# A change to a kernel

A Trainium2 kernel in raw Bass. Each change is traced through the code before it is run; then its result is given, and at the end why.

## The inputs

From the reference program:

~~~python
D_MODEL = 1024
BATCH = 1
SEQ = 256
DEPTH = 1
MEM_LEN = 256
HEAD_DIM = 64
N_HEADS = D_MODEL // HEAD_DIM
N_KV_GROUPS = 4
HEADS_PER_GROUP = N_HEADS // N_KV_GROUPS
CMP_BLOCK = 32
CMP_STRIDE = 16
SEL_BLOCK = 64
SEL_TOP_N = 16
WINDOW = 512
Q_BLOCK = 128
SEL_Q_CHUNK = 16
CONV_CH = D_MODEL
CONV_WIDTH = 31
X_HEADS = 4
X_HEAD_DIM = D_MODEL // X_HEADS
D_FF = int(math.ceil(8 * D_MODEL / 3 / 256)) * 256
REL_BUCKETS = 32
REL_MAX_DIST = 128
EPS = 1e-6
SPLIT_SIZES = (
    2 * CONV_CH,
    N_HEADS * HEAD_DIM,
    N_KV_GROUPS * HEAD_DIM,
    N_KV_GROUPS * HEAD_DIM,
    N_KV_GROUPS * HEAD_DIM,
    N_KV_GROUPS * HEAD_DIM,
    N_KV_GROUPS * HEAD_DIM,
    N_KV_GROUPS * HEAD_DIM,
    3 * N_HEADS,
    D_MODEL,
    D_MODEL,
)
N_IN = sum(SPLIT_SIZES)
SPLIT_POINTS = tuple(int(v) for v in np.cumsum(SPLIT_SIZES)[:-1])
D_MIX = D_MODEL
D_A = D_MIX // 2
D_B = D_MIX - D_A
A_GROUPS = 8
A_GROUP_DIM = D_A // A_GROUPS
CHUNK = 128
B_HEADS = 8
N_KEYS = 128
def setup_inputs(seed=0):
    out = dict(first_inputs(seed))
    for name, value in second_inputs(seed + 1).items():
        if name != "x":
            out[name + "_2"] = value
    return out
def setup_inputs(seed=0):
    import zlib
    import numpy as np
    out = dict(_drawn_inputs(seed))
    spreads = {}
    factors = {'norm_mix_g': 3.104,
     'conv_ln_g': 2.726,
     'norm_x_g': 6.649,
     'ln_v_g_2': 10.55,
     'ln_v_b_2': 9.861,
     'b_spatial_2': 10.412,
     'out_norm_a_g_2': 10.774,
     'out_norm_b_g_2': 10.305,
     'norm2_g_2': 9.936,
     'final_norm_g_2': 8.178,
     'conv_dw_b': 3.234,
     'conv_ln_b': 4.726,
     'norm_ffn_g': 4.305}
    for name, (base, spread) in spreads.items():
        noise = np.random.default_rng([zlib.crc32(name.encode()), seed]).standard_normal(out[name].shape)
        drawn = base * np.exp(spread * noise) if base else spread * noise
        out[name] = __import__('jax').numpy.asarray(drawn.astype(out[name].dtype))
    for name, factor in factors.items():
        out[name] = (out[name] * factor).astype(out[name].dtype)
    return out
~~~

## The kernel

This version passes the check below. Parts that the changes do not touch are left out, as marked.

~~~python
from contextlib import ExitStack
import math
import numpy as np
import concourse.bass as bass
from concourse import mybir
F32 = mybir.dt.float32
F32R = mybir.dt.float32r
U32 = mybir.dt.uint32
ALU = mybir.AluOpType
ACT = mybir.ActivationFunctionType
AX = mybir.AxisListType.X
P = 128
S = 256
TT = S // P
D = 1024
KC = D // P
RING = 4
# ... lines 18 to 20 left out
G, R, HD = 4, 4, 64
NH = G * R
CONV_W = 31
CMP_BLOCK, CMP_STRIDE = 32, 16
NCMP = (S - CMP_BLOCK) // CMP_STRIDE + 1
XH, XHD = 4, 256
FC = 22
# ... lines 28 to 37 stand in the diff
    UNITS += _n
(G_MIX, G_X, G_FFN, G_FINAL, G_NORM1, G_NORM2, CONV_B, CONV_LNG, CONV_LNB, G_OUT2) = range(10)
def build(nc, stream, xT_d, memT_d, cols_d, dw_d, onehot_d, relb_d, pos_d, w1_d, w2_d, ident_d, iota_d,
          lnv_d, rope_d, wsT_d, bs_d, lc_d, skT_d, fg_d, out_d):
    ctx = ExitStack()
    with ctx:
        def sb(name, shape, dt=F32):
            return ctx.enter_context(nc.sbuf_tensor(name, shape, dt))
        def sem(name):
            return ctx.enter_context(nc.semaphore(name))
# ... lines 48 to 52 left out
        h_hi = sb("hidden_hi", [P, 2, S], F32R)
        h_lo = sb("hidden_lo", [P, 2, S], F32R)
        arena = sb("arena", [P, P * S])
        ident = sb("ident", [P, P])
# ... lines 57 to 60 left out
        routeT = sb("routeT", [P, 3, S])
        hot = sb("onehots", [P, 2, 2, 2, P])
# ... lines 63 to 66 left out
        def at(offset, *dims):
            n = int(np.prod(dims))
            v = arena[:, offset:offset + n]
            if len(dims) == 2:
                v = v.rearrange("p (a b) -> p a b", a=dims[0])
            elif len(dims) == 3:
                v = v.rearrange("p (a b c) -> p a b c", a=dims[0], b=dims[1])
            elif len(dims) == 4:
                v = v.rearrange("p (a b c d) -> p a b c d", a=dims[0], b=dims[1], c=dims[2])
            return v
        xT = at(0, KC, S)
# ... lines 78 to 113 left out
        stat = at(13448, 32)
        qk2T = at(13824, 2, 4, S)
        lc = at(15872, TT, S)
        mix = at(16384, 2, TT, 512)
        tmpA = at(18432, TT, 512)
# ... lines 119 to 141 stand in the diff
        fsq = at(2048, TT, D)
        fg = at(4096, D)
        bank = [ctx.enter_context(nc.psum_tensor(f"bank{b}", [P, 512], F32)) for b in range(8)]
        bias_d = nc.dram_tensor("bias_rows", [NH, P, 512], F32, kind="Internal")
# ... lines 146 to 148 left out
        unit_done = sem("unit_done")
        bank_free = [sem(f"bank_free{b}") for b in range(8)]
        act_seq, dve_seq, pool_seq = sem("act_seq"), sem("dve_seq"), sem("pool_seq")
        consts_in, const2_in, lnv_in = sem("consts_in"), sem("const2_in"), sem("lnv_in")
# ... lines 153 to 203 left out
        sk_s = sem("sk_s")
        routed = sem("routed")
        route_t = sem("route_t")
        c_exp = sem("c_exp")
        c_sub = sem("c_sub")
        hot_ready = sem("hot_ready")
        wall_ps = sem("wall_ps")
        prod_e = sem("prod_e")
        ehid_hi = sem("ehid_hi")
        ehid_ready = sem("ehid_ready")
        fin_copy = sem("fin_copy")
        fin_out = sem("fin_out")
        fg_in = sem("fg_in")
        stored = sem("stored")
        U = FIRST
        (O_MIX, O_MEM, O_CONV, O_Y, O_X, O_XO, O_FFN, O_2, O_MIX2, O_PEER) = range(10)
        FIRST_USE = [U[n] for n in ("uconv", "xk", "pw", "wout", "xq", "xo", "ffn", "ua", "wout2", "wq2")]
        FROM_PSUM = (O_XO, O_MIX2)
        READY = [KC * (k + 1 - sum(f < k for f in FROM_PSUM)) for k in range(10)]
        uses, filled, base = [0] * 8, {}, {}
        def emptied(eng, name):
            b, n = filled[name]
            eng.wait_ge(bank_free[b], n)
        block = ctx.enter_context(nc.Block())
        @block.sync
        def _(sp):
            def load(u, slot, guarded):
                if guarded:
                    sp.wait_ge(lo_ready, u - RING + 1)
                src = stream[u] if isinstance(u, int) else stream[bass.ds(u, 1)].rearrange("a p n -> p (a n)")
# ... lines 234 to 247 left out
        def _(pe):
            def take(b, name=None):
                if uses[b]:
                    pe.wait_ge(bank_free[b], uses[b])
                uses[b] += 1
                if name is not None:
                    filled[name] = (b, uses[b])
            def drained(*banks):
                for b in banks:
                    pe.wait_ge(bank_free[b], uses[b])
# ... lines 258 to 263 left out
            def project_cols(u, b, name=None):
                s = u % RING
                unit(u)
                take(b, name)
                for c in range(KC):
                    c0 = slice(c * P, (c + 1) * P)
                    m = three(bank[b][:, 0:S], w_hi[:, s, c0], w_lo[:, s, c0], a_hi[:, c, :], a_lo[:, c, :],
                              c == 0, c == KC - 1)
                m.then_inc(unit_done, 1)
            def project_rows(u0, b, name):
                for t in range(TT):
                    take(b + t, (name, t))
                for j in range(4):
                    s = (u0 + j) % RING
                    unit(u0 + j)
                    for k in range(2):
                        c = 2 * j + k
                        n0 = slice(k * 512, (k + 1) * 512)
# ... lines 282 to 287 left out
                    m.then_inc(unit_done, 1)
            def operand(k):
                if k in FROM_PSUM:
                    drained(4, 5, 6, 7)
                else:
                    pe.wait_ge(opnd_ready, READY[k])
# ... lines 294 to 305 left out
            cj = 0
# ... lines 307 to 313 left out
            for t in range(TT):
                t0 = slice(t * P, (t + 1) * P)
                take(2 + t, ("gates", t))
                for c in range(KC):
                    n0 = slice(c * P, c * P + 3 * NH)
# ... lines 319 to 322 left out
            m.then_inc(unit_done, 1)
# ... lines 324 to 335 left out
            drained(0)
            take(2, "kcmp")
            pe.matmul(bank[2][:, 0:2 * NCMP], w2[:, 0, :], cmid[:, 0, :], start=True, stop=True).then_inc(cmp_o, 1)
            drained(1)
# ... lines 340 to 428 left out
            for h in range(XH):
# ... lines 430 to 439 left out
                drained(2 + s)
# ... lines 441 to 454 left out
            for b in range(4):
                take(b, ("ffn", b))
                for k in range(2):
                    pe.matmul(bank[b][:, k * S:(k + 1) * S], ident[:], xT[:, 2 * b + k, :], start=k == 0, stop=False,
                              skip_group_check=True)
            operand(O_FFN)
            def ffn_up(u, slot, b, free):
# ... lines 462 to 468 left out
                m.then_inc(unit_done, 1)
            def ffn_down(u, slot, f, par, last=False):
# ... lines 471 to 476 left out
                m.then_inc(unit_done, 1)
            u0 = U["ffn"]
# ... lines 479 to 502 left out
            pe.wait_ge(const2_in, 64)
# ... lines 504 to 519 left out
            drained(0, 1, 6, 7)
# ... lines 521 to 528 left out
            for h in range(H2):
# ... lines 530 to 534 left out
                for kt in range(2):
                    for t in range(TT):
                        m = pe.transpose(bank[2 + s][:, kt * S + t * P:kt * S + (t + 1) * P],
                                         prob2[:, s, t * S + kt * P:t * S + (kt + 1) * P], ident[:])
                m.then_inc(p2t, 1)
                drained(2 + s)
                take(4 + s, ("o2", h))
# ... lines 542 to 547 left out
            for c in range(KC):
                b = 4 + cj % 4
                cj += 1
                take(b, ("mixT", c))
                for t in range(TT):
                    m = pe.transpose(bank[b][:, t * P:(t + 1) * P], mix[:, c // 4, t, (c % 4) * P:(c % 4 + 1) * P], ident[:])
                m.then_inc(mix_t, 1)
            operand(O_MIX2)
            for n in range(8):
# ... lines 557 to 609 stand in the diff
                for c in range(KC):
                    c0 = slice(c * P, (c + 1) * P)
# ... lines 612 to 617 stand in the diff
                for t in range(TT):
                    t0 = slice(t * P, (t + 1) * P)
                    for half in range(2):
                        n0 = slice(half * 512, (half + 1) * 512)
                        o = bank[2 * t + half][:, :]
                        pe.matmul(o, h_hi[:, par, t0], w_hi[:, slot, n0], start=False, stop=False, skip_group_check=True)
# ... lines 624 to 644 stand in the diff
            pool.dma_start(ident[:], ident_d).then_inc(consts_in, 16)
            pool.dma_start(cols[:], cols_d).then_inc(consts_in, 16)
            pool.dma_start(onehot[0:32], onehot_d).then_inc(onehot_in, 16)
            pool.dma_start(relb[0:32], relb_d).then_inc(onehot_in, 16)
# ... lines 649 to 655 left out
            for kv in range(2):
                for half in range(2):
                    r = slice(half * HD, (half + 1) * HD)
# ... lines 659 to 661 left out
            emptied(pool, "brow")
# ... lines 663 to 668 left out
            for h in range(NH):
                pool.dma_start(bias[:, h, :], bass.AP(bias_d, h * P * 512 + P - 1, [[511, P], [1, 384]])).then_inc(bias_in, 16)
            for hh in range(NH):
# ... lines 672 to 674 left out
                for b in range(3):
                    for t in range(TT):
                        n0, n1 = [(0, P), (P, 384)][t] if b < 2 else (t * NCMP, (t + 1) * NCMP)
                        v = prob[:, s, 384 * b + n0:384 * b + n1]
                        ins = pool.tensor_scalar(v, v, rinv[:, s, 2 * b + t:2 * b + t + 1], 1.0, ALU.mult, ALU.mult)
                ins.then_inc(scaled, 1)
            for h in range(XH):
                pool.wait_ge(xs_rinv, h + 1)
                emptied(pool, ("xs", h))
                for t in range(TT):
                    v = xprob[:, h % 2, t * S:(t + 1) * S]
                    ins = pool.tensor_scalar(v, v, rinv[:, h % 2, t:t + 1], 1.0, ALU.mult, ALU.mult)
                ins.then_inc(xs_scaled, 1)
            pool.wait_ge(norm_sum, 3)
            for dst, src in ((wsT, wsT_d), (rope, rope_d), (bs, bs_d), (lc, lc_d)):
                pool.dma_start(dst, src).then_inc(const2_in, 16)
# ... lines 691 to 693 left out
            pool.dma_start(skT, skT_d).then_inc(const2_in, 16)
            pool.dma_start(iota, iota_d).then_inc(const2_in, 16)
# ... lines 696 to 698 left out
        def _(act):
            rounded, seq = [0], [0]
            def hi(u, slot):
                act.wait_ge(landed[slot], (u - slot) * (16 // RING) + 16)
                if not isinstance(u, int) or u >= RING:
                    act.wait_ge(unit_done, u - RING + 1)
                act.activation(w_hi[:, slot, :], raw[:, slot, :], ACT.Copy).then_inc(hi_ready, 1)
            def hi_to(n):
                for u in range(rounded[0], min(n, UNITS)):
                    hi(u, u % RING)
                rounded[0] = max(rounded[0], n)
            def after(ins):
                ins.then_inc(act_seq, 1)
                seq[0] += 1
                act.wait_ge(act_seq, seq[0])
            def from_unit(u):
                hi_to(u + RING)
                act.wait_ge(unit_done, u + 1)
            def copy_cols(name, n, dst, scale=1.0, func=ACT.Copy):
                from_unit(U[name] + n)
                b, _ = filled[(name, n)]
                act.activation(dst, bank[b][:, 0:S], func, scale=scale).then_inc(bank_free[b], 1)
            def copy_rows(name, first, dst, scale=1.0, func=ACT.Copy):
                from_unit(first + 3)
                for t in range(TT):
                    b, _ = filled[(name, t)]
# ... lines 725 to 730 left out
            def operand(k, source, ready, first=0, scale=None):
                hi_to(FIRST_USE[k] + RING - 1)
                act.wait_ge(unit_done, FIRST_USE[k]) if FIRST_USE[k] else None
                for c in range(KC):
                    ready(c)
                    act.activation(a_hi[:, c, :], source(c), ACT.Copy, scale=1.0 if scale is None else scale(c))\
                       .then_inc(opnd_hi, 1)
            def normed_operand(k, n):
                operand(k, lambda c: hf[:, c, :], lambda c: act.wait_ge(norm_out, KC * n + c + 1))
# ... lines 740 to 744 left out
            act.activation(brow[0:NH, 0:S], bank[2][0:NH, 0:S], ACT.Copy).then_inc(bank_free[2], 1)
# ... lines 746 to 749 left out
            for j in range(KC):
# ... lines 751 to 753 left out
                b, _ = filled[("uconv", 2 * j + 1)]
# ... lines 755 to 782 left out
            def nsa_exp(hh):
                s = hh % 2
                act.wait_ge(biased, hh + 1)
                for b in range(3):
                    for t in range(TT):
# ... lines 788 to 790 left out
                        ins = act.activation(v, v, ACT.Exp, bias=mx[:, s, k:k + 1], accum_out=sums[:, s, k:k + 1])
                ins.then_inc(exped, 1)
            nsa_exp(0)
            nsa_exp(1)
            for hh in range(NH):
# ... lines 796 to 798 left out
                act.activation(pT[:, hh % 2, 0, :], bank[2][:, 0:384], ACT.Copy).then_inc(bank_free[2], 1)
# ... lines 800 to 806 left out
            operand(O_CONV, lambda c: sq[:, c, :], lambda c: act.wait_ge(conv_act, c + 1))
            hi_to(U["wout"] + RING - 1)
            operand(O_Y, lambda c: hf[:, c, :], lambda c: act.wait_ge(y_ready, c + 1))
# ... lines 810 to 814 left out
            def x_exp(h):
# ... lines 816 to 819 left out
                for t in range(TT):
                    ins = act.activation(xprob[:, s, t * S:(t + 1) * S], bank[s][:, t * S:(t + 1) * S], ACT.Exp,
                                         bias=mx[:, s, t:t + 1], accum_out=sums[:, s, t:t + 1])
                ins.then_inc(bank_free[s], 1)
            hi_to(U["xo"] + RING - 1)
            x_exp(0)
            for h in range(XH):
# ... lines 827 to 832 left out
                act.activation(xpT[:, s, :], bank[2 + s][:, :], ACT.Copy).then_inc(bank_free[2 + s], 1)
                for k in range(2):
                    c = 2 * h + k
                    act.wait_ge(xo_done, c + 1)
                    b, _ = filled[("xo_in", c)]
                    act.activation(a_hi[:, c, :], bank[b][:, 0:S], ACT.Copy).then_inc(opnd_hi, 1)
# ... lines 839 to 841 left out
            u0 = U["ffn"]
            def ffn_act(u, k, par, f, n):
                b = 4 + 2 * par
                act.wait_ge(unit_done, u + 1)
                if f is not None:
                    act.wait_ge(hid_ready, f)
                act.activation(act2[:, par, :], bank[b][:, 0:S], ACT.Silu).then_inc(bank_free[b], 1)
            def ffn_hi(par, n, k):
                act.wait_ge(bank_free[5 + 2 * par], n)
                act.activation(h_hi[:, par, :], act2[:, par, :], ACT.Copy).then_inc(hid_hi, 1)
            n0 = base["ffn"]
# ... lines 853 to 856 left out
            with act.Fori(0, 5) as i:
                for k in range(4):
                    u, par = u0 + 2 + 3 * k, (k + 1) % 2
# ... lines 860 to 881 left out
            for n in range(2):
                for half in range(2):
                    act.wait_ge(qk_t, 2 * n + half + 1)
                    act.activation(qk2T[:, n, 2 * half:2 * half + 2, :].rearrange("p a b -> p (a b)"), bank[6 + half][:, :],
                                   ACT.Copy).then_inc(bank_free[6 + half], 1)
            def exp2(h):
                s = h % 2
                act.wait_ge(s2_biased, h + 1)
                for t in range(TT):
                    v = prob2[:, s, t * S:(t + 1) * S]
                    ins = act.activation(v, v, ACT.Exp, bias=mx[:, s, t:t + 1], accum_out=sums[:, s, t:t + 1])
                ins.then_inc(s2_exp, 1)
            exp2(0)
            for h in range(H2):
# ... lines 896 to 901 left out
                act.activation(pT2[:, s, :], bank[2 + s][:, :], ACT.Copy).then_inc(bank_free[2 + s], 1)
            row_std(stat[:, 4:8], TT + 1)
            for c in range(KC):
                act.wait_ge(mix_t, c + 1)
                b, _ = filled[("mixT", c)]
                act.activation(a_hi[:, c, :], bank[b][:, 0:S], ACT.Copy, scale=cols[:, G_OUT2, c:c + 1]).then_inc(opnd_hi, 1)
# ... lines 908 to 932 stand in the diff
                act.wait_ge(unit_done, u + 1)
                if n is not None:
                    act.wait_ge(ehid_ready, n)
                act.activation(act2[:, par, :], bank[4 + par][:, 0:S], ACT.Gelu_apprx_tanh).then_inc(bank_free[4 + par], 1)
# ... lines 937 to 956 stand in the diff
        def _(dve):
            split_done, seq = [0], [0]
            def lo(u, slot):
                dve.wait_ge(hi_ready, u + 1)
                dve.tensor_tensor(w_lo[:, slot, :], raw[:, slot, :], w_hi[:, slot, :].bitcast(F32), ALU.subtract)\
                   .then_inc(lo_ready, 1)
            def lo_to(n):
                for u in range(split_done[0], min(n, UNITS)):
                    lo(u, u % RING)
                split_done[0] = max(split_done[0], n)
            def after(ins):
                ins.then_inc(dve_seq, 1)
                seq[0] += 1
                dve.wait_ge(dve_seq, seq[0])
            def from_unit(u):
                lo_to(u + RING)
                dve.wait_ge(unit_done, u + 1)
            def squares(k, n):
                dve.tensor_tensor(sq, xT, xT, ALU.mult).then_inc(norm_sq, 1)
            def rstd(b_name):
                emptied(dve, b_name)
# ... lines 978 to 990 left out
            def residual(name):
                for j in range(KC):
                    from_unit(U[name] + j)
                    b, _ = filled[(name, j)]
                    dve.tensor_tensor(xT[:, j, :], bank[b][:, 0:S], xT[:, j, :], ALU.add).then_inc(bank_free[b], 1)
# ... lines 996 to 1006 left out
            for j in range(KC):
                from_unit(U["uconv"] + 2 * j + 1)
                emptied(dve, ("uconv", 2 * j + 1))
                b, _ = filled[("uconv", 2 * j)]
# ... lines 1011 to 1015 left out
            def tap(n):
                k, c = n // KC, n % KC
                v, w = vconv[:, c, k:k + S], dw[:, c, k:k + 1]
                if k == 0:
                    ins = dve.tensor_scalar(cacc[:, c, :], v, w, cols[:, CONV_B, c:c + 1], ALU.mult, ALU.add)
                else:
                    dve.wait_ge(taps, n - KC + 1)
                    ins = dve.scalar_tensor_tensor(cacc[:, c, :], v, w, cacc[:, c, :], ALU.mult, ALU.add)
                ins.then_inc(taps, 1)
            first, last = U["q"], U["pw"]
# ... lines 1026 to 1044 left out
            def nsa_bias(hh):
# ... lines 1046 to 1049 left out
                for b in range(2):
                    for t in range(TT):
                        n0, n1 = ((0, P), (P, 384))[t]
                        ins = dve.tensor_tensor_reduce(prob[:, s, 384 * b + n0:384 * b + n1], bank[b][:, n0:n1],
                                                       bias[:, hh, P:S] if t == 0 else bias[:, hh, 0:S], 1.0, MAX_FLOOR,
                                                       ALU.add, ALU.max, mx[:, s, 2 * b + t:2 * b + t + 1])
                    ins.then_inc(bank_free[b], 1)
                for t in range(TT):
                    j0 = CMP_BLOCK - 1 + P * (1 - t)
                    ins = dve.tensor_tensor_reduce(prob[:, s, 768 + t * NCMP:768 + (t + 1) * NCMP],
# ... lines 1060 to 1065 left out
                dve.tensor_scalar(mx[:, s, :], mx[:, s, :], -1.0, None, ALU.mult).then_inc(biased, 1)
            def nsa_scale(hh):
# ... lines 1068 to 1072 left out
                dve.tensor_tensor(r3, r3, gates[:, :, hh, :], ALU.mult).then_inc(scale_ready, 1)
            def nsa_gated(c):
                dve.wait_ge(attended, 2 * c + 2)
                b, _ = filled[("o", c)]
                dve.tensor_tensor(gatt[:, c, :], bank[b][:, 0:S], gatt[:, c, :], ALU.mult).then_inc(bank_free[b], 1)
# ... lines 1078 to 1152 left out
            def hidden_rest(par, hi_sem, ready, n):
                dve.wait_ge(hi_sem, n)
                dve.tensor_tensor(h_lo[:, par, :], act2[:, par, :], h_hi[:, par, :].bitcast(F32), ALU.subtract)\
                   .then_inc(ready, 1)
# ... lines 1157 to 1176 left out
            dve.wait_ge(unit_done, U["ua"])
            for b in range(4):
                dve.tensor_copy(xT[:, 2 * b:2 * b + 2, :].rearrange("p a b -> p (a b)"), bank[b][:, :]).then_inc(bank_free[b], 1)
# ... lines 1180 to 1188 left out
            dve.wait_ge(unit_done, U["va"] + 1)
            lo_to(U["q2"] + RING - 1)
            dve.wait_ge(const2_in, 64)
# ... lines 1192 to 1206 left out
            for n, (name, rows) in enumerate((("q2", q2), ("k2", k2))):
                for j in range(4):
                    lo_to(U[name] + j + RING)
                for t in range(TT):
# ... lines 1211 to 1215 left out
                    for k, dst in enumerate((tmpA, tmpB)):
                        ins = dve.tensor_tensor(dst[:, t, :].rearrange("p (a b) -> p a b", b=32), x3,
# ... lines 1218 to 1220 left out
                    ins = dve.tensor_tensor(xh[:, :, 1, :], ca[:, :, 1, :], sa[:, :, 0, :], ALU.add)
                    if t == 0:
                        after(ins)
                ins.then_inc(roped, 1)
# ... lines 1225 to 1227 left out
            for t in range(TT):
                emptied(dve, ("ua", t))
                dve.wait_ge(mixed, t + 1)
                for g in range(8):
                    g0 = slice(g * 64, (g + 1) * 64)
                    ins = dve.scalar_tensor_tensor(mix[:, 0, t, g0], bank[4 + t][:, g0], bs[:, g:g + 1], ua[:, t, g0],
                                                   ALU.add, ALU.mult)
                ins.then_inc(bank_free[4 + t], 1)
            def bias2(h):
# ... lines 1237 to 1240 left out
                for t in range(TT):
                    ins = dve.tensor_tensor_reduce(prob2[:, s, t * S:(t + 1) * S], bank[s][:, t * S:(t + 1) * S], lc[:, t, :],
                                                   1.0, -3e38, ALU.add, ALU.max, mx[:, s, t:t + 1])
                ins.then_inc(bank_free[s], 1)
                emptied(dve, ("s2", h))
                dve.tensor_scalar(mx[:, s, 0:TT], mx[:, s, 0:TT], -1.0, None, ALU.mult).then_inc(s2_biased, 1)
            bias2(0)
            for h in range(H2):
# ... lines 1249 to 1254 left out
                for t in range(TT):
                    ins = dve.tensor_scalar(mix[:, 1, t, h * HD2:(h + 1) * HD2], bank[4 + s][:, t * HD2:(t + 1) * HD2],
                                            rinv[:, s, t:t + 1], None, ALU.mult)
                ins.then_inc(bank_free[4 + s], 1)
            for t in range(TT):
                emptied(dve, ("mixed", t))
            for h in (H2 - 2, H2 - 1):
                emptied(dve, ("o2", h))
            for k in range(2):
                for t in range(TT):
                    after(dve.tensor_tensor_reduce(tmpA[:, 0, :], mix[:, k, t, :], mix[:, k, t, :], 1.0 / 512, 0.0, ALU.mult,
# ... lines 1266 to 1269 left out
            for k in range(2):
                for t in range(TT):
                    dve.tensor_scalar(mix[:, k, t, :], mix[:, k, t, :], stat[:, 4 + 2 * k + t:5 + 2 * k + t], None, ALU.mult)\
                       .then_inc(mix_ready, 1)
            for c in range(KC):
                dve.wait_ge(opnd_hi, KC * O_MIX2 + c + 1)
                b, _ = filled[("mixT", c)]
                dve.scalar_tensor_tensor(a_lo[:, c, :], bank[b][:, 0:S], cols[:, G_OUT2, c:c + 1], a_hi[:, c, :].bitcast(F32),
                                         ALU.mult, ALU.subtract).then_inc(bank_free[b], 1)
            residual("wout2")
# ... lines 1280 to 1287 stand in the diff
                after(dve.max(values[:, 0:8], x))
                dve.max_index(places[:, 0:8], values[:, 0:8], x)
# ... lines 1290 to 1304 stand in the diff
            flat = cidx.rearrange("p a b -> p (a b)")
            dve.tensor_scalar(cpart[:, 0, :], flat, 4, None, ALU.logical_shift_right)
            after(dve.tensor_scalar(cpart[:, 1, :], flat, TOPK - 1, None, ALU.bitwise_and))
# ... lines 1308 to 1318 stand in the diff
            after(dve.reciprocal(psm, psm))
            for t in range(TT):
                w3 = pick[:, 2, t, :].rearrange("p (h k) -> p h k", k=TOPK)
                dve.tensor_tensor(w3, w3, psm[:, t * PH:(t + 1) * PH].unsqueeze(2).to_broadcast([P, PH, TOPK]), ALU.mult)\
# ... lines 1323 to 1359 stand in the diff
                    after(dve.tensor_copy(fin[:, t, half * 512:(half + 1) * 512], bank[2 * t + half][:, :]))
            dve.tensor_tensor_reduce(fsq[:, 0, :], fin[:, 0, :], fin[:, 0, :], 1.0 / D, 0.0, ALU.mult, ALU.add, sums[:, 0, 0:1])\
               .then_inc(fin_copy, 1)
            dve.tensor_tensor_reduce(fsq[:, 1, :], fin[:, 1, :], fin[:, 1, :], 1.0 / D, 0.0, ALU.mult, ALU.add, sums[:, 0, 1:2])\
# ... lines 1364 to 1367 left out
            for t in range(TT):
                dve.scalar_tensor_tensor(fin[:, t, :], fin[:, t, :], sums[:, 0, t:t + 1], fg, ALU.mult, ALU.mult).then_inc(fin_out, 1)
# ... lines 1370 to 1381 left out
def kernel(**inputs):
# ... lines 1383 to 1396 left out
    ffn = [fa[0], fb[0]]
    for f in range(1, FC):
        ffn += [fa[f], fb[f], fd[f - 1]]
    ffn.append(fd[FC - 1])
# ... lines 1401 to 1408 stand in the diff
        c_units(glu), c_units(wq[:, feats]), c_units(wkc), c_units(wvc), c_units(wks), c_units(wkw),
        r_units(np.concatenate([wvs, wvw], axis=1)), c_units(gates), c_units(wgc[:, feats]), c_units(wga[:, feats]),
        c_units(xkv[:, :D]), r_units(xkv[:, D:D + 512]), r_units(xkv[:, D + 512:]),
        c_units(a["conv_pw_w"][0][:, feats]), c_units(a["w_out"][0][feats]), c_units(a["xq_w"][0]), c_units(a["xo_w"][0]),
        np.stack(ffn)] + [r_units(w2i[:, 512 * n:512 * (n + 1)]) for n in range(5)] + [
        c_units(a["w_out_2"][0]), c_units(a["w_query_2"][0]), np.stack(experts)])
# ... lines 1415 to 1427 left out
    host = {
# ... lines 1429 to 1431 left out
        "ident": np.eye(P, dtype=np.float32), "iota": np.tile(np.arange(P, dtype=np.float32), (P, 1)),
# ... lines 1433 to 1445 left out
~~~

## The check

Each version is built for the chip and then run in the instruction-level simulator with its race detector on. The run must end, and the outputs must be finite and agree with the reference within bounds. A version can fail by a data race, a semaphore race, a deadlock, NaN or inf, wrong values, a read of memory that it has not written, or a refusal by the build. The simulator fills memory that was never written with NaN and refuses most reads of bytes that still belong to an earlier tile.

## Change 1, to the kernel above

~~~diff
--- before.py
+++ after.py
@@ -28,10 +28,11 @@
 H2, HD2 = 8, 64
 PH, TOPK, NK = 8, 16, 128
 NEXP = 128
+EARLY = NEXP // 2
 STAGES = [("uconv", 16), ("q", 8), ("kc", 2), ("vc", 2), ("ks", 2), ("kw", 2), ("v", 4), ("gates", 1),
           ("gconv", 8), ("gattn", 8), ("xk", 8), ("xv", 8), ("pw", 8), ("wout", 8), ("xq", 8), ("xo", 8),
           ("ffn", 3 * FC), ("ua", 4), ("va", 4), ("q2", 4), ("k2", 4), ("v2", 4), ("wout2", 8),
-          ("wq2", 16), ("experts", 2 * NEXP)]
+          ("wq2", 2 * PH), ("expert_u", EARLY), ("expert_v", EARLY), ("experts", 2 * (NEXP - EARLY))]
 FIRST, UNITS = {}, 0
 for _name, _n in STAGES:
     FIRST[_name] = UNITS
@@ -119,23 +120,23 @@
         tmpB = at(19456, TT, 512)
         prob2 = at(20480, 2, 512)
         pT2 = at(21504, 2, 512)
-        skT = at(31488, 2, P)
-        qq = at(22528, 2 * PH, S)
-        sc = at(26624, TT, 2 * PH, NK)
-        rest = at(30720, 256)
-        cand = at(6144, TT * PH, TOPK, TOPK)
-        val = at(10240, TT, PH, 2, TOPK)
-        idx = at(10752, TT, PH, 2, TOPK).bitcast(U32)
-        idxf = at(11264, TT, PH, 2, TOPK)
-        cval = at(11776, TT * PH, TOPK)
-        cidx = at(12032, TT * PH, TOPK).bitcast(U32)
-        cpart = at(12288, 2, TT * PH * TOPK).bitcast(U32)
-        cpartf = at(12800, 2, TT * PH * TOPK)
-        pick = at(13824, 3, TT, PH * TOPK)
-        eq = at(15872, P, TOPK)
-        prod = at(17920, PH, TOPK, TOPK)
-        psm = at(19968, TT * PH)
-        iota = at(20224, P)
+        qq = at(16384, 2 * PH, S)
+        eq = at(16384, P, TOPK)
+        prod = at(18432, PH, TOPK, TOPK)
+        sc = at(20480, TT, 2 * PH, NK)
+        cand = at(20480, TT * PH, TOPK, TOPK)
+        rest = at(24576, 256)
+        val = at(24832, TT, PH, 2, TOPK)
+        idx = at(25344, TT, PH, 2, TOPK).bitcast(U32)
+        idxf = at(25856, TT, PH, 2, TOPK)
+        cval = at(26368, TT * PH, TOPK)
+        cidx = at(26624, TT * PH, TOPK).bitcast(U32)
+        cpart = at(26880, 2, TT * PH * TOPK).bitcast(U32)
+        cpartf = at(27392, 2, TT * PH * TOPK)
+        pick = at(27904, 3, TT, PH * TOPK)
+        psm = at(28672, TT * PH)
+        iota = at(28688, P)
+        skT = at(28816, 2, P)
         iota_k = sb("iota_k", [P, P], mybir.dt.bfloat16)
         wall = at(0, P, S)
         fin = at(0, TT, D)
@@ -557,53 +558,28 @@
                 project_cols(U["wout2"] + n, 4 + cj % 4, ("wout2", n))
                 cj += 1
             norm(5)
-            operand(O_PEER)
-            for n in range(16):
-                project_cols(U["wq2"] + n, 4 + cj % 4, ("wq2", n))
-                cj += 1
-            pe.wait_ge(const2_in, 96)
-            drained(4, 5, 6, 7)
-            for t in range(TT):
-                for n in range(4):
-                    b = n % 4
-                    take(b, ("sk", t, n))
-                    for j in range(4):
-                        hp = 4 * n + j
-                        m = pe.matmul(bank[b][:, j * NK:(j + 1) * NK], qq[:, hp, t * P:(t + 1) * P], skT[:, hp % 2, :],
-                                      start=True, stop=True)
-                    m.then_inc(sk_s, 1)
-            for t in range(TT):
-                pe.wait_ge(routed, t + 1)
-                take(4 + t, ("route", t))
-                for n in range(3):
-                    m = pe.transpose(bank[4 + t][:, n * P:(n + 1) * P], pick[:, n, t, :], ident[:])
-                m.then_inc(route_t, 1)
-            drained(4, 5)
             for t in range(TT):
                 for half in range(2):
                     b = 2 * t + half
                     take(b)
                     for j in range(4):
-                        m = pe.matmul(bank[b][:, j * P:(j + 1) * P], xT[:, 4 * half + j, t * P:(t + 1) * P], ident[:],
-                                      start=j == 0, stop=False, skip_group_check=True)
-                m.then_inc(wall_ps, 1)
-            for b in (4, 5):
-                uses[b] += 1
-            base["wall"] = uses[4:6]
-            with pe.Fori(0, S // 8) as i:
-                for q in range(2):
-                    pe.wait_ge(bank_free[4 + q], i + (uses[4 + q] - 1))
-                    for j in range(4):
-                        n = 4 * q + j
-                        pair, k = n // 2, n % 2
-                        if k == 0:
-                            pe.wait_ge(hot_ready, i * 4 + (pair + 1))
-                        m = pe.matmul(bank[4 + q][:, j * P:(j + 1) * P], hot[:, pair % 2, k, 1, :], hot[:, pair % 2, k, 0, :],
-                                      start=True, stop=True)
-                        if k == 1:
-                            m.then_inc(wall_ps, 1)
-            for b in (4, 5):
-                uses[b] += S // 8 - 1
+                        pe.matmul(bank[b][:, j * P:(j + 1) * P], xT[:, 4 * half + j, t * P:(t + 1) * P], ident[:],
+                                  start=j == 0, stop=False, skip_group_check=True)
+            operand(O_PEER)
+            def subkey_scores(hp):
+                b = 6 + hp % 2
+                emptied(pe, ("wq2", hp))
+                take(b, ("sk", hp))
+                for t in range(TT):
+                    m = pe.matmul(bank[b][:, t * NK:(t + 1) * NK], qq[:, hp, t * P:(t + 1) * P], skT[:, hp % 2, :],
+                                  start=True, stop=True)
+                m.then_inc(sk_s, 1)
+            pe.wait_ge(const2_in, 96)
+            for n in range(2 * PH):
+                project_cols(U["wq2"] + n, 4 + n % 2, ("wq2", n))
+                if n:
+                    subkey_scores(n - 1)
+            subkey_scores(2 * PH - 1)
             def expert_up(u, slot, b, free):
                 pe.wait_ge(lo_ready, u + 1)
                 pe.wait_ge(bank_free[b], free)
@@ -612,6 +588,34 @@
                     m = three(bank[b][:, 0:S], w_hi[:, slot, c0], w_lo[:, slot, c0], a_hi[:, c, :], a_lo[:, c, :],
                               c == 0, c == KC - 1)
                 m.then_inc(unit_done, 1)
+            u0 = U["expert_u"]
+            with pe.Fori(0, EARLY // RING) as i:
+                for k in range(RING):
+                    b = 4 + k % 2
+                    expert_up(i * RING + (u0 + k), (u0 + k) % RING, b, i * 2 + (uses[b] + k // 2))
+            for b in (4, 5):
+                uses[b] += EARLY // 2
+            for t in range(TT):
+                pe.wait_ge(routed, t + 1)
+                take(6 + t, ("route", t))
+                for n in range(3):
+                    m = pe.transpose(bank[6 + t][:, n * P:(n + 1) * P], pick[:, n, t, :], ident[:])
+                m.then_inc(route_t, 1)
+            with pe.Fori(0, S // 8) as i:
+                for q in range(2):
+                    pe.wait_ge(bank_free[6 + q], i * 2 + uses[6 + q])
+                    for j in range(4):
+                        n = 4 * q + j
+                        pair, k = n // 2, n % 2
+                        if k == 0:
+                            pe.wait_ge(hot_ready, i * 4 + (pair + 1))
+                        m = pe.matmul(bank[6 + q][:, j * P:(j + 1) * P], hot[:, pair % 2, k, 1, :], hot[:, pair % 2, k, 0, :],
+                                      start=True, stop=True)
+                        if k == 1:
+                            m.then_inc(wall_ps, 1)
+            for b in (6, 7):
+                uses[b] += 2 * (S // 8)
+            base["wall"] = uses[6:8]
             def expert_down(u, slot, n, par, last=False):
                 pe.wait_ge(lo_ready, u + 1)
                 pe.wait_ge(ehid_ready, n + 1)
@@ -624,21 +628,26 @@
                         pe.matmul(o, h_hi[:, par, t0], w_lo[:, slot, n0], start=False, stop=False, skip_group_check=True)
                         m = pe.matmul(o, h_lo[:, par, t0], w_hi[:, slot, n0], start=False, stop=last, skip_group_check=True)
                 m.then_inc(unit_done, 1)
+            u0 = U["expert_v"]
+            with pe.Fori(0, EARLY // RING) as i:
+                for k in range(RING):
+                    expert_down(i * RING + (u0 + k), (u0 + k) % RING, i * RING + k, k % 2)
+            late = NEXP - EARLY
             u0 = U["experts"]
             base["experts"] = uses[4:6]
             expert_up(u0, u0 % RING, 4, uses[4])
-            with pe.Fori(0, NEXP // 2 - 1) as i:
+            with pe.Fori(0, late // 2 - 1) as i:
                 for k in range(2):
                     b = 4 + (k + 1) % 2
                     had = uses[b] + (1 if k == 1 else 0)
                     u = u0 + 1 + 2 * k
                     expert_up(i * 4 + u, u % RING, b, i + had)
-                    expert_down(i * 4 + (u + 1), (u + 1) % RING, i * 2 + k, k % 2)
-            n = NEXP - 1
+                    expert_down(i * 4 + (u + 1), (u + 1) % RING, i * 2 + (EARLY + k), k % 2)
+            n = late - 1
             u = u0 + 1 + 2 * (n - 1)
             expert_up(u, u % RING, 5, uses[5] + n // 2)
-            expert_down(u + 1, (u + 1) % RING, n - 1, (n - 1) % 2)
-            expert_down(u + 2, (u + 2) % RING, n, n % 2, last=True)
+            expert_down(u + 1, (u + 1) % RING, EARLY + n - 1, (n - 1) % 2)
+            expert_down(u + 2, (u + 2) % RING, EARLY + n, n % 2, last=True)
         @block.gpsimd
         def _(pool):
             pool.dma_start(xT, xT_d).then_inc(x_in, 16)
@@ -908,25 +917,54 @@
             hi_to(U["wq2"] + RING - 1)
             norm(5)
             normed_operand(O_PEER, 5)
-            for j in range(16):
+            def subkey_copy(hp):
+                act.wait_ge(sk_s, hp + 1)
+                b, _ = filled[("sk", hp)]
+                act.activation(sc[:, :, hp, :], bank[b][:, 0:S].rearrange("p (t k) -> p t k", t=TT), ACT.Copy)\
+                   .then_inc(bank_free[b], 1)
+            for j in range(2 * PH):
                 copy_cols("wq2", j, qq[:, j, :])
-            for t in range(TT):
-                for n in range(4):
-                    act.wait_ge(sk_s, 4 * t + n + 1)
-                    b, _ = filled[("sk", t, n)]
-                    act.activation(sc[:, t, 4 * n:4 * n + 4, :].rearrange("p a b -> p (a b)"), bank[b][:, :], ACT.Copy)\
-                       .then_inc(bank_free[b], 1)
+                if j:
+                    subkey_copy(j - 1)
+            subkey_copy(2 * PH - 1)
+            u0 = U["expert_u"]
+            with act.Fori(0, EARLY // RING) as i:
+                for k in range(RING):
+                    u = u0 + k
+                    hi(i * RING + (u + 3), (u + 3) % RING)
+                    act.wait_ge(unit_done, i * RING + (u + 1))
+                    act.activation(wall[:, bass.ds(i * RING + k, 1), :].rearrange("p a t -> p (a t)"), bank[4 + k % 2][:, 0:S],
+                                   ACT.Gelu_apprx_tanh).then_inc(bank_free[4 + k % 2], 1)
             act.wait_ge(c_sub, 1)
             act.activation(pick[:, 2, :, :], pick[:, 2, :, :], ACT.Exp).then_inc(c_exp, 1)
             for t in range(TT):
                 act.wait_ge(route_t, t + 1)
-                act.activation(routeT[:, :, t * P:(t + 1) * P], bank[4 + t][:, 0:384].rearrange("p (a b) -> p a b", a=3), ACT.Copy)\
-                   .then_inc(bank_free[4 + t], 1)
+                act.activation(routeT[:, :, t * P:(t + 1) * P], bank[6 + t][:, 0:384].rearrange("p (a b) -> p a b", a=3), ACT.Copy)\
+                   .then_inc(bank_free[6 + t], 1)
             with act.Fori(0, S // 8) as i:
                 for q in range(2):
-                    act.wait_ge(wall_ps, i * 4 + (2 + 2 * q + 2))
-                    act.activation(wall[:, :, bass.ds(i * 8 + 4 * q, 4)].rearrange("p i t -> p t i"),
-                                   bank[4 + q][:, :].rearrange("p (t i) -> p t i", t=4), ACT.Copy).then_inc(bank_free[4 + q], 1)
+                    act.wait_ge(wall_ps, i * 4 + (2 * q + 2))
+                    act.activation(wall[:, EARLY:, bass.ds(i * 8 + 4 * q, 4)].rearrange("p i t -> p t i"),
+                                   bank[6 + q][:, :].rearrange("p (t i) -> p t i", t=4)[:, :, EARLY:], ACT.Copy)\
+                       .then_inc(bank_free[6 + q], 1)
+            u0 = U["expert_v"]
+            for q in range(2):
+                act.wait_ge(bank_free[6 + q], base["wall"][q])
+            def early_hi(n, par):
+                act.activation(h_hi[:, par, :], wall[:, bass.ds(n, 1), :].rearrange("p a t -> p (a t)"), ACT.Copy)\
+                   .then_inc(ehid_hi, 1)
+            early_hi(0, 0)
+            with act.Fori(0, EARLY // RING - 1) as i:
+                for k in range(RING):
+                    act.wait_ge(unit_done, i * RING + (u0 + k))
+                    early_hi(i * RING + (k + 1), (k + 1) % 2)
+                    hi(i * RING + (u0 + k + 3), (u0 + k + 3) % RING)
+            for n in range(EARLY - RING, EARLY):
+                if n + 1 < EARLY:
+                    act.wait_ge(unit_done, u0 + n)
+                    early_hi(n + 1, (n + 1) % 2)
+                hi(u0 + n + 3, (u0 + n + 3) % RING)
+            rounded[0] = u0 + EARLY + 3
             u0 = U["experts"]
             n0 = base["experts"]
             def expert_gelu(u, par, n):
@@ -937,20 +975,20 @@
             def expert_hi(par, n):
                 act.wait_ge(prod_e, n + 1)
                 act.activation(h_hi[:, par, :], act2[:, par, :], ACT.Copy).then_inc(ehid_hi, 1)
-            hi_to(u0 + RING - 1)
             expert_gelu(u0, 0, None)
             hi(u0 + 3, (u0 + 3) % RING)
             expert_hi(0, 0)
-            with act.Fori(0, NEXP // 2 - 1) as i:
+            late = NEXP - EARLY
+            with act.Fori(0, late // 2 - 1) as i:
                 for k in range(2):
                     u, par = u0 + 1 + 2 * k, (k + 1) % 2
                     hi(i * 4 + (u + 3), (u + 3) % RING)
-                    expert_gelu(i * 4 + u, par, i * 2 + (k + 1))
+                    expert_gelu(i * 4 + u, par, i * 2 + (EARLY + k + 1))
                     hi(i * 4 + (u + 4), (u + 4) % RING)
                     expert_hi(par, i * 2 + (1 + k))
-            n = NEXP - 1
+            n = late - 1
             u = u0 + 1 + 2 * (n - 1)
-            expert_gelu(u, 1, n)
+            expert_gelu(u, 1, EARLY + n)
             expert_hi(1, n)
             row_std(sums[:, 0, 0:TT], TT + 2)
         @block.vector
@@ -1280,8 +1318,6 @@
             squares(0, 5)
             normed(5, G_NORM2, hf)
             operand_rest(O_PEER, lambda c: hf[:, c, :])
-            for j in range(16):
-                from_unit(U["wq2"] + j)
             dve.wait_ge(const2_in, 96)
             after(dve.tensor_copy(iota_k[:], iota))
             def top16(x, values, places, spare):
@@ -1290,15 +1326,24 @@
                 after(dve.match_replace(spare, values[:, 0:8], x, -3.4e38))
                 after(dve.max(values[:, 8:16], spare))
                 after(dve.max_index(places[:, 8:16], values[:, 8:16], spare))
-            for t in range(TT):
-                for hp in range(2 * PH):
-                    emptied(dve, ("sk", t, hp // 4))
+            for hp in range(2 * PH):
+                if hp == 0:
+                    from_unit(U["wq2"])
+                if hp + 1 < 2 * PH:
+                    from_unit(U["wq2"] + hp + 1)
+                emptied(dve, ("sk", hp))
+                for t in range(TT):
                     top16(sc[:, t, hp, :], val[:, t, hp // 2, hp % 2, :], idx[:, t, hp // 2, hp % 2, :], rest[:, 0:NK])
+            end = U["expert_v"] + RING - 1
+            def early_lo(k):
+                lo_to(min(split_done[0] + k, end))
             after(dve.tensor_copy(idxf, idx))
+            early_lo(2)
             for t in range(TT):
                 after(dve.tensor_tensor(cand[:, t * PH:(t + 1) * PH, :, :], val[:, t, :, 0, :].unsqueeze(3).to_broadcast([P, PH, TOPK, TOPK]),
                                         val[:, t, :, 1, :].unsqueeze(2).to_broadcast([P, PH, TOPK, TOPK]), ALU.add))
             for n in range(TT * PH):
+                early_lo(2)
                 top16(cand[:, n, :, :].rearrange("p a b -> p (a b)"), cval[:, n, :], cidx[:, n, :], rest)
             dve.tensor_tensor(pick[:, 2, :, :].rearrange("p t (h k) -> p (t h) k", k=TOPK), cval,
                               cval[:, :, 0:1].to_broadcast([P, TT * PH, TOPK]), ALU.subtract).then_inc(c_sub, 1)
@@ -1308,11 +1353,15 @@
             after(dve.tensor_copy(cpartf, cpart))
             for t in range(TT):
                 for k in range(2):
+                    early_lo(2)
                     after(dve.tensor_tensor(eq, cpartf[:, k, t * P:(t + 1) * P].unsqueeze(2).to_broadcast([P, P, TOPK]),
                                             iota_k[:, 0:TOPK].unsqueeze(1).to_broadcast([P, P, TOPK]), ALU.is_equal))
+                    early_lo(2)
                     after(dve.tensor_tensor(prod, eq.rearrange("p (h k) j -> p h k j", h=PH),
                                             idxf[:, t, :, k, :].unsqueeze(2).to_broadcast([P, PH, TOPK, TOPK]), ALU.mult))
+                    early_lo(2)
                     after(dve.tensor_reduce(pick[:, k, t, :], prod.rearrange("p h k j -> p (h k) j"), AX, ALU.add))
+            lo_to(end)
             dve.wait_ge(c_exp, 1)
             w3 = pick[:, 2, :, :].rearrange("p t (h k) -> p (t h) k", k=TOPK)
             after(dve.tensor_reduce(psm, w3, AX, ALU.add))
@@ -1323,37 +1372,71 @@
                    .then_inc(routed, 1)
             for t in range(TT):
                 emptied(dve, ("route", t))
-            with dve.Fori(0, S // 8) as i:
-                for pair in range(4):
-                    dve.wait_ge(wall_ps, i * 4 + (pair + 1))
-                    for k in range(2):
-                        def r(n):
-                            return routeT[:, n, bass.ds(i * 8 + (2 * pair + k), 1)]
-                        dve.tensor_scalar(hot[:, pair % 2, k, 0, :], iota_k[:], r(0), r(2), ALU.is_equal, ALU.mult)
-                        ins = dve.tensor_scalar(hot[:, pair % 2, k, 1, :], iota_k[:], r(1), None, ALU.is_equal)
-                    ins.then_inc(hot_ready, 1)
-            u0, n0, nw = U["experts"], base["experts"], base["wall"]
-            def expert_product(par, tile, n, done):
+            def pair_hots(i, pair, guard):
+                if guard is not None:
+                    dve.wait_ge(wall_ps, guard)
+                for k in range(2):
+                    def r(n):
+                        return routeT[:, n, bass.ds(i * 8 + (2 * pair + k), 1)]
+                    dve.tensor_scalar(hot[:, pair % 2, k, 0, :], iota_k[:], r(0), r(2), ALU.is_equal, ALU.mult)
+                    ins = dve.tensor_scalar(hot[:, pair % 2, k, 1, :], iota_k[:], r(1), None, ALU.is_equal)
+                ins.then_inc(hot_ready, 1)
+            def weighted(i, q):
+                dve.wait_ge(wall_ps, i * 4 + (2 * q + 2))
+                v = wall[:, 0:EARLY, bass.ds(i * 8 + 4 * q, 4)]
+                w = bank[6 + q][:, :].rearrange("p (t i) -> p i t", t=4)[:, 0:EARLY, :]
+                dve.tensor_tensor(v, w, v, ALU.mult).then_inc(bank_free[6 + q], 1)
+            pair_hots(0, 0, None)
+            pair_hots(0, 1, None)
+            last = S // 8 - 1
+            with dve.Fori(0, last) as i:
+                pair_hots(i, 2, i * 4 + 1)
+                pair_hots(i, 3, i * 4 + 2)
+                weighted(i, 0)
+                pair_hots(i + 1, 0, i * 4 + 3)
+                pair_hots(i + 1, 1, i * 4 + 4)
+                weighted(i, 1)
+            pair_hots(last, 2, last * 4 + 1)
+            pair_hots(last, 3, last * 4 + 2)
+            weighted(last, 0)
+            weighted(last, 1)
+            u0 = U["expert_v"]
+            for q in range(2):
+                dve.wait_ge(bank_free[6 + q], base["wall"][q])
+            def early_rest(n, par):
+                dve.wait_ge(ehid_hi, n + 1)
+                dve.tensor_tensor(h_lo[:, par, :], wall[:, bass.ds(n, 1), :].rearrange("p a t -> p (a t)"),
+                                  h_hi[:, par, :].bitcast(F32), ALU.subtract).then_inc(ehid_ready, 1)
+            early_rest(0, 0)
+            with dve.Fori(0, EARLY // RING - 1) as i:
+                for k in range(RING):
+                    early_rest(i * RING + (k + 1), (k + 1) % 2)
+                    lo(i * RING + (u0 + k + 3), (u0 + k + 3) % RING)
+            for n in range(EARLY - RING, EARLY):
+                if n + 1 < EARLY:
+                    early_rest(n + 1, (n + 1) % 2)
+                lo(u0 + n + 3, (u0 + n + 3) % RING)
+            split_done[0] = u0 + EARLY + 3
+            u0, n0 = U["experts"], base["experts"]
+            def expert_product(par, tile, n):
                 dve.wait_ge(bank_free[4 + par], n)
                 w = wall[:, bass.ds(tile, 1), :].rearrange("p a t -> p (a t)")
                 dve.tensor_tensor(act2[:, par, :], act2[:, par, :], w, ALU.mult).then_inc(prod_e, 1)
-            lo_to(u0 + RING - 1)
-            for b in (4, 5):
-                dve.wait_ge(bank_free[b], n0[b - 4])
-            expert_product(0, 0, n0[0] + 1, 0)
+            expert_product(0, EARLY, n0[0] + 1)
             lo(u0 + 3, (u0 + 3) % RING)
-            hidden_rest(0, ehid_hi, ehid_ready, 1)
-            with dve.Fori(0, NEXP // 2 - 1) as i:
+            hidden_rest(0, ehid_hi, ehid_ready, EARLY + 1)
+            late = NEXP - EARLY
+            with dve.Fori(0, late // 2 - 1) as i:
                 for k in range(2):
                     u, par = u0 + 1 + 2 * k, (k + 1) % 2
                     lo(i * 4 + (u + 3), (u + 3) % RING)
-                    expert_product(par, i * 2 + (1 + k), i + (n0[par] + 1 + (k + 1) // 2), 0)
+                    expert_product(par, i * 2 + (EARLY + 1 + k), i + (n0[par] + 1 + (k + 1) // 2))
                     lo(i * 4 + (u + 4), (u + 4) % RING)
-                    hidden_rest(par, ehid_hi, ehid_ready, i * 2 + (k + 2))
-            n = NEXP - 1
-            expert_product(1, n, n0[1] + 1 + n // 2, 0)
+                    hidden_rest(par, ehid_hi, ehid_ready, i * 2 + (EARLY + k + 2))
+            n = late - 1
+            expert_product(1, EARLY + n, n0[1] + 1 + n // 2)
             hidden_rest(1, ehid_hi, ehid_ready, NEXP)
-            dve.wait_ge(prod_e, NEXP)
+            dve.wait_ge(prod_e, NEXP - EARLY)
             dve.wait_ge(unit_done, UNITS)
             for t in range(TT):
                 for half in range(2):
@@ -1401,8 +1484,8 @@
     w2i = a["w_in_2"][0]
     eu = a["expert_u_2"][0].reshape(NEXP, P, KC, P).transpose(0, 3, 2, 1).reshape(NEXP, P, D)
     ev = a["expert_v_2"][0].reshape(NEXP, P, D)
-    experts = [eu[0]]
-    for n in range(1, NEXP):
+    experts = [*eu[:EARLY], *ev[:EARLY], eu[EARLY]]
+    for n in range(EARLY + 1, NEXP):
         experts += [eu[n], ev[n - 1]]
     experts.append(ev[NEXP - 1])
     stream = np.concatenate([
~~~

### Trace

1. Hunks in order.
- STAGES: the 256 expert units split into expert_u 64, expert_v 64, experts 128; UNITS is unchanged.
- Arena: qq/eq/prod move to 16384..20480, sc/cand to 20480..24576, small buffers to 24576..29072 (pick 27904, iota 28688, skT 28816).
- PE: the xT seed of banks 0-3 moves before `operand(O_PEER)` and loses its two `wall_ps` increments; wq2 uses banks 4/5, subkey scores banks 6/7.
- PE: early expert_up loop (banks 4/5); route transposes and one-hot matmuls move to banks 6/7; `uses += 2*(S//8)`.
- PE: early expert_down loop; late loop shifted by EARLY.
- ACT: `subkey_copy`, Gelu into `wall[:, 0:64]`, copy of banks 6/7 into `wall[:, 64:]`, `early_hi`.
- ACT late loop: shifted counts.
- DVE: top16 interleaved with `from_unit`, `early_lo`, `pair_hots`, `weighted`, `early_rest`, shifted late loop.
- Host: stream order eu[:64], ev[:64], then alternating.

2. Aliases. `wall` row n covers floats 256n..256n+256, so rows 0..63 are 0..16384 and rows 64..127 are 16384..32768. Does eq/prod overwrite qq too soon? DVE writes eq after `emptied(dve, ("sk", 15))`, which follows `sk_s` 16, raised by the last matmul reading qq. Closed. cand overwrites sc only after the `after` chain of top16 on DVE. ACT writes `wall[:, 64:]` over pick, psm and idxf after `wall_ps` ≥ 2, which follows `hot_ready`, which follows `emptied(dve, ("route", t))`, so the transposes of pick are complete. The pool waits before the skT/iota DMAs (691-693) and the buffers of lines 78-113 are left out.

3. Seed of banks 0-3. PE reads xT after `norm(5)`, whose body is left out; DVE's `squares(0, 5)` follows `residual("wout2")`. The Gelu into wall row 0 overwrites xT only after `unit_done` ≥ expert_u+1. The Trainium skill, "TensorE: Matmul & The Clock Gate", states that matmuls start and end in program order, so the seed reads have ended. No printed later matmul with `start=True` targets banks 0-3, so the accumulation keeps its bits.

4. wq2 and subkey interleave. PE order: project 0, project 1, subkey 0, project 2, subkey 1. Subkey hp waits for ACT's copy of wq2 hp and, through `take`, for the copy of sk hp-2, which ACT does right after `copy_cols` hp-1. DVE at hp=0 splits through wq2+4 and waits `unit_done` ≥ wq2+2; hi(wq2+4) comes in `copy_cols` 1, which needs only unit wq2. At hp=14 `split_done` = wq2+19 = expert_u+3, equal to ACT's `rounded` after `copy_cols` 15. No cycle forms.

5. Early up loop. Free counts for bank 4: i=0,k=0 waits uses[4]; k=2 waits uses+1; i=1,k=0 uses+2; i=15,k=2 uses+31; ACT gives 32 increments per bank, matching `EARLY // 2`. ACT rounds expert_u+3 through expert_u+66 = expert_v+2. DVE's `early_lo` covers 2+32+24 = 58 units and `lo_to(end)` the last 6 of 64. `c_sub` is raised before `lo_to(end)` and `c_exp` is awaited after it, while ACT leaves its loop without needing either. The counts agree.

6. `wall_ps` and `hot`. With the two seed increments gone, pair p of trip i gives value 4i+p+1. `pair_hots(i, 2, i*4+1)` rewrites hot[0] after pair 0; `pair_hots(i+1, 0, i*4+3)` after pair 2; `pair_hots(i+1, 1, i*4+4)` after pair 3. PE trip i, q=1 needs `weighted(i-1, 1)`, which DVE reaches after guard 4(i-1)+4, already met. Last trip 31: guards 125, 126, then 126 and 128, of 128 in total. Closed.

7. `bank_free[6+q]` in that loop. PE waits `i*2 + uses`: trip 0 needs the route copy, trip 1 two more, trip 31 62 more. Neither reader can post trip i's increment before PE fills trip i, so each value is met only by all earlier increments. `base["wall"]` = uses+64 matches 32 from ACT and 32 from DVE. No semaphore race.

8. Two readers of one bank. ACT: `act.wait_ge(wall_ps, i * 4 + (2 * q + 2))`, then reads `bank[6 + q]...[:, :, EARLY:]`. DVE in `weighted`: `dve.wait_ge(wall_ps, i * 4 + (2 * q + 2))`, then reads `bank[6 + q]...[:, 0:EARLY, :]`. Both cover all 128 partitions of the same bank, columns t*128+64..127 against t*128+0..63. Does anything order them? At i=0,q=0 ACT waits only `wall_ps` ≥ 2. DVE before `weighted(0, 0)` waits `wall_ps` ≥ 1, 2, 2; its last `bank_free` wait was the route one. ACT's increment goes to `bank_free[6]`, on which only PE waits inside the loop; DVE's goes to the same place. No edge joins the two reads, in any of the 64 (i, q) pairs. The Trainium skill, "PSUM — Partial Sum Buffer", states that two engines on one bank and quadrant at once raise a collision error, a ScalarE read with a VectorE read included and disjoint columns included, and that colliding readers get wrong data. This is an unordered bank conflict, first on bank 6.

9. Operands of `weighted`: one PSUM input, one SBUF input, fp32 SBUF output, shapes [P, 64, 4] on both sides; legal on DVE. The Gelu values in v are ordered by ACT's loop, `c_exp`, DVE's wait. Each call touches its own 4 token columns.

10. Early down loop. ACT and DVE both wait `base["wall"]`, so wall is final. `early_hi(n+1)` overwrites h_hi of expert n-1 after `unit_done` ≥ u0+n, meaning down n-1 is complete, and PE started it only after `ehid_ready` ≥ n, so DVE's read is also over. The loop covers early_hi 1..60 and hi u0+3..u0+62; the tail covers 61..63 and u0+63..u0+66 = experts+2. DVE mirrors this, and its h_lo write inherits the order through `ehid_hi`.

11. Late loop. `expert_gelu(u0, 0, None)` waits `unit_done` ≥ u0+1, after all early downs. `ehid_hi` and `ehid_ready` continue from 64: first waits are 65, the last 128. `prod_e` runs 1..64 and DVE's final wait is 64. Last hi: i=30,k=1 gives u0+127, the final unit. The host order matches the stages. The wait that guards the fg load over wall is left out.

12. Weighing. Counts, aliases and ring order close on printed lines. The one open fault is step 8: ACT and DVE released onto bank 6, then bank 7, by the same `wall_ps` value with nothing between them, on every trip. It precedes everything in the early-down and late stages. The version is expected to fail with a PSUM bank conflict reported as a data race; the remaining chance of a pass lies in a detector that lets read against read through.

Verdict before the run: it fails with a data race (chance of passing: 27 in 100).

### Result

The version failed with a data race.

~~~text
PsumBankConflict: PSUM bank conflict (core 0): DVE READ(bank6) and the earlier Activation READ(bank6) both use PSUM bank 6, partitions 0-31, and nothing orders them: the earlier instruction is Activation instruction #750 and engine DVE is only synchronized with Activation instructions through #749.
Prior Instruction I-7036 : ACT Activation out=[dt.float32@arena_set:R[Activation_tmp_7034][[32768, 128], [1, 4], [256, 64]]] in=[dt.float32@bank6_set+64:[[512, 128], [128, 4], [1, 64]], 0, 1, 0] func=ActivationFunctionType.Copy  update:S[bank_free6]++1
Current Instruction I-9866 : DVE TensorTensor out=[dt.float32@arena_set:R[DVE_tmp_9869][[32768, 128], [256, 64], [1, 4]]] in=[dt.float32@bank6_set:[[512, 128], [1, 64], [128, 4]], dt.float32@arena_set:R[DVE_tmp_9869][[32768, 128], [256, 64], [1, 4]]] op=AluOpType.mult  update:S[bank_free6]++1
~~~

## Trying a fix

Step 8 names this fault: Activation instruction #750, the `wall[:, EARLY:]` copy, and the DVE product in `weighted` read bank 6 unordered. Both reads must stay, so `weighted` has to wait for that trip's ACT increment of `bank_free[6 + q]`; bank 7 needs it too.

~~~diff
--- before.py
+++ after.py
@@ -1384,4 +1384,5 @@
             def weighted(i, q):
                 dve.wait_ge(wall_ps, i * 4 + (2 * q + 2))
+                dve.wait_ge(bank_free[6 + q], i * 2 + (base["wall"][q] - 2 * (S // 8) + 1))
                 v = wall[:, 0:EARLY, bass.ds(i * 8 + 4 * q, 4)]
                 w = bank[6 + q][:, :].rearrange("p (t i) -> p i t", t=4)[:, 0:EARLY, :]
~~~

Before trip i, bank 6 + q holds the route count plus 2i. Only ACT can add the next one, since DVE adds its own after the wait and the PE refills only after both. ACT waits for `wall_ps` alone there, so no cycle forms. The last wait is the final count minus one. The main remaining risk is a later fault in stages not yet reached, such as the left-out guard of the fg load. Chance of passing: 77 in 100.

The patched version passed the check.

The run confirms that the added wait clears the conflict and that no later stage fails the check; the patched version was not run on a chip. The patch cures the fault: on banks 6 and 7 DVE's product now follows that trip's ACT copy. It gives up the overlap of those two reads on one bank, and what follows `weighted` in DVE's program order waits with it. The try's "has to wait" is too strong: ACT's copy could instead wait for DVE's product, as long as one of the two reads follows the other. The left-out guard of the fg load, which the forecast could only guess at, raised no failure.

## Why change 1 failed

The deciding rule is in the Trainium skill, "PSUM — Partial Sum Buffer": two engines must stay apart per bank and 32-partition quadrant, read against read and disjoint columns included. In the kernel before the change, ACT alone read that loop's banks, so the PE's wait on `bank_free` and ACT's wait on `wall_ps` were all the order they needed.

A chip can meet this fault too (not run): the same page reports status 1004 and mostly wrong data when such readers overlap.

The trace in hindsight. Step 8 decided it. The result settles step 12's doubt: the detector does refuse read against read.

Step 5's clause that ACT "leaves its loop without needing either" holds for `c_sub` and `c_exp` only. The step leaves out that ACT's loop needs `lo_to(end)`: its last trip waits `unit_done` ≥ expert_u+64, so unit expert_u+63, while `early_lo` splits 58 units from expert_u+3, through expert_u+60. No cycle follows, since `lo_to(end)` precedes DVE's `c_exp` wait.

Steps 2, 3 and 11 rested on left-out lines (pool waits, `norm`, the fg load); the patched version leaves those places unchanged and passes.

To carry over. When a change gives a PSUM bank a second engine, reading or writing, check that wherever both use the same 32-partition quadrant, one access is ordered after the other's completion, directly or through a chain of waits. A shared wait on the producer's semaphore and disjoint columns do not separate two engines within one bank and quadrant.
